# A change to a kernel

A Trainium2 kernel in raw Bass. Each change is traced through the code before it is run; then its result is given, and at the end why.

## The inputs

From the reference program:

~~~python
D_MODEL = 1024
BATCH = 1
SEQ = 1024
DEPTH = 1
CHUNK = 64
CONV_WIDTH = 3
CONV_DIM = D_MODEL // 2
CONV_GROUPS = 8
RET_HEADS = 4
RET_DIM = D_MODEL - CONV_DIM
RET_HEAD_DIM = RET_DIM // RET_HEADS
MIX_DIM = CONV_DIM + RET_DIM
IN_DIM = 3 * CONV_DIM + 4 * RET_DIM
D_FF = 4 * D_MODEL
ROPE_BASE = 10000.0
DECAY_OFFSET = 5.0
EPS = 1e-6
N_MOD = 6
A_HEADS = 8
A_HEAD_DIM = 64
A_WIDTH = A_HEADS * A_HEAD_DIM
IDX_HEADS = 4
IDX_DIM = 64
TOPK_MAX = 256
B_HEADS = 8
B_NOPE_DIM = 64
B_ROPE_DIM = 32
B_QK_DIM = B_NOPE_DIM + B_ROPE_DIM
B_V_DIM = 64
B_WIDTH = B_HEADS * B_V_DIM
Q_LORA = 256
KV_LORA = 128
ROPE_THETA = 10000.0
REL_BUCKETS = 32
REL_MAX_DIST = 128
N_BRANCHES = 2
D_FF_2 = 4 * D_MODEL
Q_BLOCK = 128
NEG_INF = -1e30
IN_SIZES = (A_WIDTH, A_HEAD_DIM, A_HEAD_DIM, IDX_HEADS * IDX_DIM, IDX_DIM, IDX_HEADS,
            Q_LORA, KV_LORA, B_ROPE_DIM, N_BRANCHES * D_MODEL)
D_IN = sum(IN_SIZES)
_drawn_inputs = setup_inputs
def setup_inputs(seed=0):
    out = dict(first_inputs(seed))
    for name, value in second_inputs(seed + 1).items():
        if name != "x":
            out[name + "_2"] = value
    return out
def setup_inputs(seed=0):
    import zlib
    import numpy as np
    out = dict(_drawn_inputs(seed))
    spreads = {}
    factors = {'b_ada': 2.948,
     'g_post_mix': 2.99,
     'g_pre_mlp': 3.041,
     'g_post_mlp': 3.231,
     'attn_norm_g_2': 6.442,
     'b_gate_2': 8.0,
     'q_latent_norm_g_2': 8.0,
     'kv_latent_norm_g_2': 8.0,
     'mlp_norm_g_2': 9.009,
     'final_norm_g_2': 7.423}
    for name, (base, spread) in spreads.items():
        noise = np.random.default_rng([zlib.crc32(name.encode()), seed]).standard_normal(out[name].shape)
        drawn = base * np.exp(spread * noise) if base else spread * noise
        out[name] = __import__('jax').numpy.asarray(drawn.astype(out[name].dtype))
    for name, factor in factors.items():
        out[name] = (out[name] * factor).astype(out[name].dtype)
    return out
~~~

## The kernel

This version passes the check below. Parts that the changes do not touch are left out, as marked.

~~~python
from contextlib import ExitStack
import numpy as np
import concourse.bass as bass
from concourse import mybir
F32 = mybir.dt.float32
F32R = mybir.dt.float32r
BF16 = mybir.dt.bfloat16
I32 = mybir.dt.int32
ALU = mybir.AluOpType
ACT = mybir.ActivationFunctionType
AX = mybir.AxisListType.X
P = 128
S = 1024
D = 1024
KC = D // P
NB = S // P
HALF = 512
DFF = 4 * D
EPS = 1e-6
RET_HEADS, RET_DIM, CHUNK = 4, 128, 64
CONV = 4
A_HEADS, A_DIM = 8, 64
IDX_HEADS, TOPK = 4, 256
B_HEADS, B_NOPE, B_ROPE, B_QK, B_V = 8, 64, 32, 96, 64
BUCKETS = 32
# ... lines 26 to 51 left out
def constants():
# ... lines 53 to 57 left out
    half = RET_DIM // 2
# ... lines 59 to 77 left out
    rep = np.zeros((P, P))
# ... lines 79 to 94 left out
CONST_AT, CONST = constants()
# ... lines 96 to 99 left out
def build(nc, x, positions, w_ada, w_in, w_out, w_fc1, w_fc2, positions_2, w_in_2, w_uq_2, w_ukv_2,
          w_branch_a_2, w_branch_b_2, w_out_2, w_ff1_2, w_ff2_2, rel_bias_2, vec, const, out):
    ctx = ExitStack()
    with ctx:
# ... lines 104 to 116 left out
        RAW = [place(f"RAW{j}", 1024) for j in range(2)]
        WHI = [place(f"WHI{j}", 1024, F32R) for j in range(2)]
        WLO = [place(f"WLO{j}", 1024, F32R) for j in range(2)]
        H0 = taken[0]
        H = place("H", KC * S, F32R)
        L0 = taken[0]
        L = place("L", KC * S, F32R)
        K0 = taken[0]
# ... lines 125 to 127 left out
        Y = place("Y", KC * S)
        X0 = taken[0]
        X = place("X", KC * S)
        IDN = place("IDN", P)
        SC = place("SC", 16)
        IDB = place("IDB", P // 2, BF16)
        TRB = place("TRB", P // 2, BF16)
# ... lines 135 to 140 left out
        ZERO = place("ZERO", 8)
        SSQ = place("SSQ", 8)
        DLT = place("DLT", 8)
        KDEC = place("KDEC", 8)
        assert Y0 % S == 0 and taken[0] <= arena_words - 16, taken[0]
        def region(name, start, words, dt=F32):
            return place(name, words, dt, at=start)
        def chunk(t, k, n=1, rows=slice(0, P)):
            return t[rows, k * S:(k + n) * S]
        XT = region("XT", Y0, 8192)
# ... lines 151 to 154 left out
        STG = region("STG", K0 + 4096, 3 * P)
# ... lines 156 to 158 left out
        SQ = [region("SQ0", K0 + 12288, S), region("SQ1", K0 + 6144, S)]
        SCALE_ROW = SQ[0][0:1, :]
        ROT_C = region("ROT_C", K0 + 7168, S)
        ROT_S = region("ROT_S", K0 + 8192, S)
        DEC = region("DEC", K0 + 9216, S)
        ACC = region("ACC", K0 + 11264, S)
        R_QR, R_KR, R_VT, R_VTOK, R_G, R_KTOK, R_QD, R_SD = [region(n, X0 + 1024 * i, S) for i, n in enumerate(
            ["R_QR", "R_KR", "R_VT", "R_VTOK", "R_G", "R_KTOK", "R_QD", "R_SD"])]
# ... lines 167 to 172 left out
        YQS, YACCS = [[half_buffers(name, e, 2 * n) for e in range(2)] for n, name in enumerate(["YQ", "YACC"])]
        N32S = [half_buffers("N32A", e, 4) + half_buffers("N32B", e, 6) for e in range(2)]
        BEHIND = [K0 + 11264 + HALF * i for i in range(4)]
        XACC = region("XACC", BEHIND[0], HALF)
# ... lines 177 to 182 stand in the diff
        AVKR = region("AVKR", X0 + 7168, S)
        SCORE_AT, n = {}, 0
        for b in range(2, NB):
# ... lines 186 to 191 left out
        KEY, FLIP, CAND, NEXT = [region(n, Y0 + 7632 + 8 * i, 8, I32) for i, n in enumerate(["KEY", "FLIP", "CAND", "NEXT"])]
        REACH = region("REACH", Y0 + 7664, 8)
# ... lines 194 to 196 left out
        RSUM = region("RSUM", Y0 + 7608, 8)
# ... lines 198 to 208 left out
        WUQ = region("WUQ", K0 + 10240, 2 * S)
        WUKV = region("WUKV", K0 + 12288, S)
# ... lines 211 to 219 left out
        AQH = region("AQH", K0 + 8192, 4 * S, F32R)
# ... lines 221 to 234 left out
        REP = region("REP", K0 + 10240, P)
        TAB = region("TAB", K0 + 10368, 8)
# ... lines 237 to 246 left out
        PS = ctx.enter_context(nc.psum_tensor("PS", [P, 8 * HALF], F32))
        def bank(b, n=1, rows=slice(0, P)):
            return PS[rows, b * HALF:(b + n) * HALF]
        xs = nc.dram_tensor("x_scratch", [P, KC * S], F32).ap()
        gs = nc.dram_tensor("gate_scratch", [16, P, S], F32).ap()
        s_const = sem("const_in")
        s_x = [sem(f"x_in{j}") for j in range(4)]
        s_dec = sem("decays_in")
        s_rot = sem("rotation_tables")
        s_raw = [sem(f"raw_in{j}") for j in range(2)]
# ... lines 257 to 259 left out
        s_dlt = sem("bias_steps_copied")
        s_gm = sem("first_modulations_ready")
        s_msum = sem("modulation_weights_added")
        s_ada = sem("modulation_group_summed")
        s_whi = sem("weight_high_part")
        s_zero = sem("zero_ready")
        s_w = sem("weight_split")
        s_mm = sem("product_done")
# ... lines 268 to 272 left out
        s_xt = sem("x_transposed")
        s_xsq = sem("x_squared")
        s_xs0, s_xnt, s_xnc = sem("x_normed"), sem("normed_x_transposed"), sem("normed_x_copied")
        s_xc = sem("x_copied")
# ... lines 277 to 290 left out
        s_hi = sem("activation_high_part")
        s_lo = sem("activation_low_part")
        s_nlo = sem("normed_low_part")
        s_dve = sem("dve_own")
# ... lines 295 to 297 left out
        s_mod = sem("modulations_ready")
# ... lines 299 to 301 left out
        s_r_q, s_r_k, s_r_qd = sem("ret_q"), sem("ret_k"), sem("ret_q_decayed")
        s_r_vT, s_r_kT = sem("ret_v_transposed"), sem("ret_k_transposed")
# ... lines 304 to 306 left out
        s_r_o, s_r_sq, s_r_og, s_ret_y = sem("ret_out"), sem("ret_squares"), sem("ret_gated"), sem("ret_done")
# ... lines 308 to 324 left out
        s_tab, s_tp = sem("bias_table_in"), sem("bias_steps_product")
# ... lines 326 to 331 left out
        ident = IDN[:, :]
        ones = SC[:, 0:1]
        eps = SC[:, 1:2]
# ... lines 335 to 340 left out
        def w_tile(w, r0, kc, c0, nc_):
            return w[r0:r0 + kc * P, c0:c0 + nc_].rearrange("(k p) n -> p k n", p=P)
        def k_n(t, kc, n):
            return t[:, 0:kc * n].rearrange("p (k n) -> p k n", k=kc)
        W_IN = []
# ... lines 346 to 354 left out
        OWNER = {}
        for w, (kind, _, _) in enumerate(W_IN):
            OWNER[w] = "act" if kind in ("xin", "v", "g") else "dve"
        W_OUT0 = len(W_IN)
# ... lines 359 to 361 left out
        def reads(w):
            who = OWNER[w]
            return (s_eva if who == "act" else s_evv), sum(OWNER[v] == who for v in range(w + 1))
        def w_bank(w):
            return 4 * (w % 2)
# ... lines 367 to 370 left out
        M1 = Counts(MLP1, sum(v == "act" for v in OWNER.values()), sum(v == "dve" for v in OWNER.values()),
# ... lines 372 to 416 left out
        def loads(w):
            return sum(DMAS.get(v, 1) for v in range(w % 2, w + 1, 2))
# ... lines 419 to 424 left out
        def half(t, k, e):
            return t[:, k * S + e * HALF:k * S + (e + 1) * HALF]
# ... lines 427 to 430 left out
        ROPE_UPS = 4
# ... lines 432 to 452 left out
        @block.sync
        def _(sp):
            sp.dma_start(IDN[:, :], const[:, 0:P]).then_inc(s_const, 16)
# ... lines 456 to 467 stand in the diff
            def load_ada(n):
                sp.wait_ge(s_msum, n - 3)
                k, c = n % KC, D * ADA_GROUPS[n // KC + 1]
                sp.dma_start(ADA[n % 4][:, :], w_ada[k * P:(k + 1) * P, c:c + D]).then_inc(s_ada_in[n % 4], 16)
            def load_w(w, src, kc, n):
# ... lines 473 to 488 stand in the diff
            sp.wait_ge(s_xc, KC)
            sp.dma_start(xs, X[:, :]).then_inc(s_xs, 16)
            n = ADA_EARLY
# ... lines 492 to 496 left out
            for w in range(2, len(W_IN)):
                load_w(w, w_tile(w_in, 0, KC, W_IN[w][2], P), KC, P)
# ... lines 499 to 502 left out
            for i in range(4):
                load_w(W_OUT0 + i, w_tile(w_out, 0, KC, i * P, P), KC, P)
            sp.wait_ge(s_xs, 16)
            sp.wait_ge(s_ret_y, RET_HEADS)
            sp.dma_start(X[:, :], xs).then_inc(s_xr, 16)
            for h in range(4, 16):
                load_w(W_OUT0 + h, w_tile(w_out, 0, KC, (h % 8) * P, P), KC, P)
            def mlp_loads(m, up, down, halved=False):
                down_v = down.rearrange("(g k p) n -> g p k n", k=4, p=P)
                def group(g, w0):
                    for i in range(8):
                        w = 8 * g + (w0 + i)
                        sp.wait_ge(s_w, w - 1)
# ... lines 516 to 521 left out
                        sp.dma_start(dst, src).then_inc(s_raw[i % 2], 16)
                if not halved:
# ... lines 524 to 527 left out
                    sp.dma_start(GAIN[:, :], vec[n:n + KC, :].rearrange("k p -> (k p)").partition_broadcast(P)).then_inc(s_gain, 16)
                    for i in range(12):
                        w = LAST.w + i
                        sp.wait_ge(s_w, w - 1)
# ... lines 532 to 535 left out
                        sp.dma_start(dst, src).then_inc(s_raw[i % 2], 16)
# ... lines 537 to 579 left out
            def load_branch(m):
# ... lines 581 to 584 left out
                sp.dma_start(k_n(RAW[w % 2], 4, 256), w_tile(src, 0, 4, 256 * c, 256)).then_inc(s_raw[w % 2], 16)
# ... lines 586 to 588 left out
            sp.wait_ge(s_mm, BR0)
# ... lines 590 to 593 left out
            sp.dma_start(POSB[:, :].bitcast(I32), positions_2.partition_broadcast(P)).then_inc(s_c4, 16)
            for dst, name in ((SEL, "sel"), (REACHED, "reach")):
                c, n = CONST_AT[name]
                sp.dma_start(dst[:, :], const[:, c:c + n]).then_inc(s_c4, 16)
# ... lines 598 to 611 left out
            for i in range(8):
                w = OUT0 + i
                if i == 2:
                    sp.wait_ge(s_mm, OUT0)
                    sp.wait_ge(s_xs, X_STORED)
                    sp.dma_start(X[:, :], xs).then_inc(s_xr, 16)
                sp.wait_ge(s_w, w - 1)
                sp.dma_start(k_n(RAW[w % 2], KC, P), w_tile(w_out_2, 0, KC, i * P, P)).then_inc(s_raw[w % 2], 16)
# ... lines 620 to 626 left out
        def _(pool):
            def split(j, w, loads, n=1024, free=True):
                pool.wait_ge(s_raw[j], 16 * loads)
                if free:
                    pool.wait_ge(s_mm, w - 1)
                nc.gpsimd.tensor_add(WHI[j][:, 0:n], RAW[j][:, 0:n], ZERO[:, 0:1].to_broadcast([P, n])).then_inc(s_whi, 1)
                pool.wait_ge(s_whi, w + 1)
# ... lines 634 to 644 stand in the diff
                    pool.wait_ge(c_ts, KC * q + k + 1)
                else:
                    pool.wait_ge(c_n32, 4 * (q - 2) + k + 1)
                pool.wait_ge(c_hi, KC * q + k + 1)
                nc.gpsimd.tensor_sub(half(L, k, e), N32S[x_side(q)][k][:, :], half(H, k, e).bitcast(F32)
                                     ).then_inc(c_lop, 1)
# ... lines 651 to 657 stand in the diff
                if w == W_OUT0 + 16:
                    chain_lows(0, 2)
            for t in range(2, 32):
                if t == 13:
# ... lines 662 to 664 left out
                low_part(M1.w + t)
            def mlp_splits(m, start, stop):
                with pool.Fori(start, stop) as g:
                    for i in range(8):
                        split(i % 2, 8 * g + (m.w + i), 4 * g + loads(m.w + i))
            pool.wait_ge(s_whi, M1.w + 32)
            mlp_splits(M1B, HEAD, GROUPS - TAIL)
            for t in range(2):
                split(t, M1T.w + t, loads(M1T.w + t))
            for t in range(2, 32):
# ... lines 675 to 678 left out
                low_part(M1T.w + t)
# ... lines 680 to 692 left out
            pool.wait_ge(s_whi, BR0)
            for w in range(BR0, MLP2):
                split(w % 2, w, loads(w))
                if w == BR0 + 1:
                    pool.wait_ge(s_tpd, 1)
                    for c in range(4):
                        hi = chunk(AQH, c)
                        nc.gpsimd.tensor_add(hi, chunk(AQP, c), ZERO[:, 0:1].to_broadcast([P, S])).then_inc(s_aqh, 1)
# ... lines 701 to 726 left out
        def _(pe):
            mm = nc.tensor.matmul
            def transpose(dst, src, n=P):
                return nc.tensor.transpose(dst, src, ident[0:n, 0:n])
            def product(w, first_of=None, ready=None, at=0):
                pe.wait_ge(s_w, w + 1)
                if w >= 2:
                    pe.wait_ge(*reads(w - 2))
                hi, lo = k_n(WHI[w % 2], KC, P), k_n(WLO[w % 2], KC, P)
                b = w_bank(w)
                for k in range(KC):
                    if first_of is not None:
                        pe.wait_ge(first_of[0], first_of[1] + k + 1)
                    if ready is not None:
                        ready(k)
                    for n, (wt, a) in enumerate(((hi, H), (hi, L), (lo, H))):
                        for t in range(2):
                            last = mm(bank(b + t), wt[:, k, :], half(a, (k + at) % KC, t),
                                      start=(k == 0 and n == 0), stop=(k == KC - 1 and n == 2))
                last.then_inc(s_mm, 1)
            def sums(r, acc, b):
                for t in range(NB):
                    last = mm(bank(b)[:, t:t + 1], acc[:, t * P:(t + 1) * P], ones, start=True, stop=True)
                last.then_inc(s_ss, 1)
            def spread(r, b):
                pe.wait_ge(s_rs, r + 1)
                for t in range(NB):
# ... lines 754 to 764 stand in the diff
                return last
            for b in range(NB):
                if b % 2 == 0:
                    pe.wait_ge(s_x[b // 2], 16)
                if b >= 2:
# ... lines 770 to 776 stand in the diff
                for t in range(2):
                    last = mm(bank(4 + t)[0:1, :], SILC[:, k:k + 1], ADA_FIRST[m % 12][:, t * HALF:(t + 1) * HALF],
                              start=(k == 0), stop=(k == KC - 1))
                last.then_inc(s_scale, 1)
                pe.wait_ge(s_xs0, k + 1)
                if k < 2:
                    pe.wait_ge(s_xc, NB - 1 + k)
# ... lines 784 to 786 left out
            def ada(g):
                pe.wait_ge(s_msum, KC * g)
                for i in range(8):
                    last = mm(bank(6)[:, 8 * g + i:8 * g + i + 1], MSUM[0 if g < 2 else 1 + g % 2][:, i * P:(i + 1) * P],
                              ones, start=True, stop=True)
                last.then_inc(s_ada, 1)
            ada(1)
            pe.wait_ge(s_scale, KC + 1)
# ... lines 795 to 800 stand in the diff
                pe.wait_ge(s_xnc, NB)
                order = [(k, j) for k in range(4) for j in range(2)] + [(k, j) for j in range(2) for k in range(4, KC)]
                for k, j in order:
                    pe.wait_ge(s_nlo, k + 1)
                    hi, lo = k_n(WHI[j], KC, P), k_n(WLO[j], KC, P)
                    for n, (wt, a) in enumerate(((hi, H), (hi, L), (lo, H))):
                        for e in range(2):
                            last = mm(bank(4 * j + e), wt[:, k, :], half(a, k, e),
# ... lines 809 to 829 stand in the diff
                    last = mm(bank(2, 2)[:, t * P:(t + 1) * P], R_KR[:, t * P:(t + 1) * P],
                              R_QR[:, t * P:(t + 1) * P], start=True, stop=True)
                last.then_inc(s_r_sc, 1)
                pe.wait_ge(s_r_ktok, h + 1)
                for t in range(NB - 1):
                    last = mm(bank(6, 2)[:, t * P:(t + 1) * P], R_KTOK[:, t * P:(t + 1) * P],
                              R_VTOK[:, t * P:(t + 1) * P], start=True, stop=True)
                last.then_inc(s_r_kv, 1)
            def ret_b(h):
# ... lines 839 to 841 left out
                for t in range(NB):
                    o = bank(2, 2)[:, t * P:(t + 1) * P]
                    last = mm(o, R_VTOK[:, t * P:(t + 1) * P], R_SD[:, t * P:(t + 1) * P],
                              start=True, stop=(t == 0))
                    if t:
                        last = mm(o, R_ST[:, (t - 1) * P:t * P], R_QD[:, t * P:(t + 1) * P],
# ... lines 848 to 850 left out
                pe.wait_ge(s_r_sq, h + 1)
                sums(1 + h, R_SQ, 6)
            for w, (kind, h, _) in enumerate(W_IN):
# ... lines 854 to 860 stand in the diff
                    ret_b(h - 1)
                if kind == "k" and h:
                    ret_c(h - 1)
                if kind == "v" and h:
# ... lines 865 to 873 stand in the diff
                pe.wait_ge(c_yac if stage == 0 else c_xac, (KC - 1) * (q + 1))
                for t in range(4):
                    last = mm(bank(3 - stage)[:, t:t + 1], acc[:, t * P:(t + 1) * P], ones, start=True, stop=True)
                last.then_inc(c_ss, 1)
            def chain_spread(q, stage):
                e = q % 2
                pe.wait_ge(c_rs, 2 * q + stage + 1)
                for t in range(4):
                    last = mm(bank(2 + stage)[:, t * P:(t + 1) * P], RS[:, 4 * e + t:4 * e + t + 1].to_broadcast([P, P]),
                              ident, start=True, stop=True)
# ... lines 884 to 896 left out
                        chain_sums(q, 1)
                    if p == 9 and k == 6:
                        chain_spread(q, 1)
# ... lines 900 to 906 stand in the diff
                    if q is not None:
                        chain_products(q, p, k)
                    for n, (wt, a) in enumerate(((hi, acts[0]), (hi, acts[1]), (lo, acts[0]))):
                        last = mm(bank(w_bank(w)), wt[:, k, :], half(a, k, e),
                                  start=(k == 0 and n == 0), stop=(k == KC - 1 and n == 2))
                last.then_inc(s_mm, 1)
            def half_down(w, e, hidden, lows=None, q=None, p=None):
                pe.wait_ge(s_w, w + 1)
                pe.wait_ge(*reads(w - 2))
                hi, lo = k_n(WHI[w % 2], 4, 256), k_n(WLO[w % 2], 4, 256)
                for k in range(4):
                    if lows is not None:
                        pe.wait_ge(s_lo, lows + k + 1)
                    for c in range(2):
                        if q is not None:
                            chain_products(q, p, 2 * k + c)
                        for n, (wt, a) in enumerate(((hi, hidden[0]), (hi, hidden[1]), (lo, hidden[0]))):
                            last = mm(bank(w_bank(w) + c), wt[:, k, c * P:(c + 1) * P], half(a, k, e),
                                      start=(k == 0 and n == 0), stop=(k == 3 and n == 2))
# ... lines 926 to 934 stand in the diff
                    pe.wait_ge(s_eva, m.act)
                    pe.wait_ge(s_evv, m.dve)
                def group(g, first, tiles=8):
                    for i in range(tiles):
                        w = 8 * g + (m.w + i)
                        pe.wait_ge(s_w, w + 1)
# ... lines 941 to 948 left out
                        if i < 4:
                            hi, lo = k_n(WHI[i % 2], KC, P), k_n(WLO[i % 2], KC, P)
                            for k in range(KC):
                                if first and i == 0:
                                    pe.wait_ge(first_of[0], first_of[1] + k + 1)
                                for n, (wt, a) in enumerate(((hi, act_hi), (hi, act_lo), (lo, act_hi))):
                                    for t in range(2):
                                        last = mm(bank(b + t), wt[:, k, :], a[:, k * S + t * HALF:k * S + (t + 1) * HALF],
                                                  start=(k == 0 and n == 0), stop=(k == KC - 1 and n == 2))
                        else:
                            hi, lo = k_n(WHI[i % 2], 4, 256), k_n(WLO[i % 2], 4, 256)
                            for k in range(4):
                                if i == 4:
                                    pe.wait_ge(s_lo, 4 * g + (m.lo + k + 1))
# ... lines 963 to 968 left out
                        last.then_inc(s_mm, 1)
# ... lines 970 to 979 left out
            def half_blocks(m, blocks, q):
                for n, (g, e) in enumerate(blocks):
                    for i in range(8):
# ... lines 983 to 985 left out
                        if i < 4:
                            ready = chain_ready(q - 1 + e) if i == 0 and n % 2 == 0 and m is M1 else None
# ... lines 988 to 1053 left out
            for u in range(UPS):
# ... lines 1055 to 1062 left out
                if u < 8:
                    at = (512, 768, 640, 896)[u] if u < ROPE_UPS else P * (u - ROPE_UPS)
                    for k in range(2):
                        wt = WUQ[:, k * S + at:k * S + at + P]
# ... lines 1067 to 1069 left out
                elif u < 12:
                    wt = WUKV[:, P * (u - 8):P * (u - 7)]
                    for t in range(2):
                        last = mm(b[:, t * HALF:(t + 1) * HALF], wt, CKVB[:, t * HALF:(t + 1) * HALF], start=True, stop=True)
                elif u < 16:
                    wt = WUKV[:, HALF:]
# ... lines 1076 to 1167 left out
            def wide(w, acts, first_of):
                pe.wait_ge(s_w, w + 1)
                pe.wait_ge(*reads(w - 2))
                hi, lo = k_n(WHI[w % 2], 4, 256), k_n(WLO[w % 2], 4, 256)
# ... lines 1172 to 1200 left out
            def last_down(j):
# ... lines 1202 to 1207 left out
                hi, lo = k_n(WHI[w % 2], 4, 256), k_n(WLO[w % 2], 4, 256)
                for k in range(4):
                    if j == 0:
                        pe.wait_ge(s_lo, LAST.lo + k + 1)
# ... lines 1212 to 1215 left out
                last.then_inc(s_mm, 1)
# ... lines 1217 to 1241 left out
        def _(act):
            A = nc.scalar.activation
            def copy_out(w, dst, fn=ACT.Copy, **kw):
                act.wait_ge(s_mm, w + 1)
                return A(dst, bank(w_bank(w), 2), fn, **kw).then_inc(s_eva, 1)
            def root(r, b, n=D):
                act.wait_ge(s_ss, r)
                act.wait_ge(s_rs, r)
                A(SS[:, :], bank(b)[:, 0:NB], ACT.Sqrt, bias=eps, scale=1.0 / n).then_inc(s_std, 1)
            act.wait_ge(s_vt, 1)
# ... lines 1252 to 1275 stand in the diff
            act.wait_ge(s_xnc, NB)
            for k in range(KC):
                A(chunk(H, k), chunk(XN, k), ACT.Identity, scale=MODA[:, k:k + 1], bias=MOD[:, 8 + k:9 + k]).then_inc(s_hi, 1)
            act.wait_ge(s_red, 1)
            A(ROT_S[:, :], CT[:, :], ACT.Sin, scale=sgn1).then_inc(s_sin, 1)
            A(ROT_C[:, :], CT[:, :], ACT.Sin, scale=0.5).then_inc(s_sin, 1)
            for w, (kind, h, _) in enumerate(W_IN):
                if kind == "xin":
                    if h:
                        act.wait_ge(*reads(w - 2))
                    copy_out(w, CX[:, :])
                elif kind == "v":
                    copy_out(w, R_VT[:, :])
# ... lines 1289 to 1312 stand in the diff
            def high_part(w):
                act.wait_ge(s_raw[w % 2], 16 * loads(w))
                act.wait_ge(s_mm, w - 1)
                A(WHI[w % 2][:, :], RAW[w % 2][:, :], ACT.Copy).then_inc(s_whi, 1)
            def chain_root(q, stage):
# ... lines 1318 to 1320 left out
                A(SS[:, 4 * e:4 * e + 4], bank(3 - stage)[:, 0:4], ACT.Sqrt, bias=eps, scale=1.0 / D).then_inc(c_std, 1)
            def chain_square(q, k):
# ... lines 1323 to 1328 left out
                A(to, half(X, k, q % 2), ACT.Square).then_inc(c_xsq, 1)
            def chain_high(q, k):
                to, full = half(H, k, q % 2), N32S[x_side(q)][k][:, :] if k < 4 else bank(6 + k % 2)
                if q < 2:
                    act.wait_ge(c_ts, KC * q + k + 1)
                    A(to, full, ACT.Copy).then_inc(c_hi, 1)
                else:
                    src = NT[k % 3][:, :] if k < 4 else full
                    act.wait_ge(c_nm, KC * q + k + 1)
                    A(to, src, ACT.Copy, scale=vcol("attn_norm_g_2", k)).then_inc(c_hi, 1)
                    if k < 4:
                        A(full, src, ACT.Copy, scale=vcol("attn_norm_g_2", k)).then_inc(c_n32, 1)
            def branch_squared(h, src):
# ... lines 1342 to 1345 left out
                A(to[:, :], src, ACT.Square).then_inc(c_ysq, 1)
# ... lines 1347 to 1359 left out
            def chain_act_long(q, p):
# ... lines 1361 to 1367 left out
                    chain_root(q, 1)
                if 9 <= p <= 12:
                    chain_high(q, 2 * p - 18)
# ... lines 1371 to 1381 stand in the diff
                    high_part(w + 2)
                A(half(Y, i, e), bank(w_bank(w)), ACT.Copy, scale=MODA[:, 8 + i:9 + i]).then_inc(s_eva, 1)
                if h >= 7:
                    chain_act_short(0, h - 8)
            chain_act_long(1, -1)
            def half_blocks(m, blocks, n0, last, chain):
                for n in range(n0, len(blocks)):
                    g, e = blocks[n]
                    for i in range(8):
                        t = 8 * n + i
                        w, u = m.w + t, 4 * n + i
                        act.wait_ge(s_mm, w + 1)
                        if t + 2 < last:
                            high_part(w + 2)
                        if i < 4:
                            if u >= 2:
                                act.wait_ge(*reads(w - 2 if i >= 2 else w - 6))
                            A(RL[i % 2][:, 0:HALF], bank(w_bank(w)), ACT.Relu).then_inc(s_h32, 1)
                            act.wait_ge(s_h32, m.f32 + u + 1)
                            A(half(FH, i, e), RL[i % 2][:, 0:HALF], ACT.Square).then_inc(s_hi, 1)
                        chain(n, i)
            half_blocks(M1, BLOCKS1, 0, 32, lambda n, i: chain_act_long(1, 8 * n + i))
            def mlp_act(m, hid_hi, between=None, start=0):
                def group(g, first):
                    for i in range(4):
                        act.wait_ge(s_mm, 8 * g + (m.w + i + 1))
# ... lines 1408 to 1411 left out
                        A(chunk(hid_hi, i), RL[i % 2][:, :], ACT.Square).then_inc(s_hi, 1)
# ... lines 1413 to 1421 left out
            act.wait_ge(s_lo, M1.lo + 8 * HEAD)
            mlp_act(M1B, FH, start=HEAD)
            def tail_act(n, i):
                e = n // 2
                if n % 2 == 1 and i >= 5:
                    for c in range(i - 5, i - 4 if i < 7 else 4):
                        act.wait_ge(*reads(M1T.w + 8 * n + 4 + c))
# ... lines 1429 to 1445 left out
            def index_relus(first, last):
                for m in range(first, last):
# ... lines 1448 to 1451 left out
                    A(RT[m % 2][:, 0:n], bank(2 + 4 * (m % 2), 2)[:, 0:n], ACT.Relu,
                      scale=float(A_DIM) ** -0.5).then_inc(s_rel, 1)
# ... lines 1454 to 1514 left out
            for u in range(ROPE_UPS, UPS):
                act.wait_ge(s_up, u + 1)
                b = bank(2 * (u % 4), 2)
                if u < 8:
                    h, scale = 2 * (u - ROPE_UPS), float(B_QK) ** -0.5
# ... lines 1520 to 1559 left out
            for n in range(128 + 3):
# ... lines 1561 to 1585 left out
                if n < 128:
# ... lines 1587 to 1594 left out
                    A(PB[n % 2][:, 0:w], bank(2 * (n % 2), 2)[:, 0:w], ACT.Exp, bias=NMX[:, n % 2:n % 2 + 1],
                      accum_out=RSUM[:, n % 8:n % 8 + 1]).then_inc(s_exp, 1)
# ... lines 1597 to 1601 left out
            for k in range(4):
                A(chunk(H, k), chunk(YA, k), ACT.Copy).then_inc(s_hi, 1)
            for k in range(KC):
                act.wait_ge(s_evv, reads(BR0 + 2 * (k // 2) + 1)[1])
                if k == 4:
                    act.wait_ge(s_mm, BR0 + 7)
                A(chunk(H, (k + 4) % KC), chunk(Y, k), ACT.Copy).then_inc(s_hi, 1)
            for i in range(8):
                act.wait_ge(*reads(OUT0 + i))
                square(KC + i, chunk(X, i))
                A(chunk(A2H, i), chunk(X, i), ACT.Copy, scale=vcol("mlp_norm_g_2", i)).then_inc(s_hi, 1)
            act.wait_ge(*added(2 * KC - 1))
            def squared_roots():
                act.wait_ge(s_bc, 7)
                A(MS2[:, :], bank(2, 2), ACT.Square).then_inc(s_ms2, 1)
            mlp_act(M2, F2H, {1: lambda: root(7, 6), 3: squared_roots})
            def final_root(t, b):
                act.wait_ge(s_ft, t + 1)
                act.wait_ge(s_rs, 8)
                A(RL[t % 2][:, :], bank(b, 2), ACT.Square, accum_out=SSQ[:, t:t + 1]).then_inc(s_sq, 1)
                act.wait_ge(s_sq, KC + t + 1)
                A(SS[:, t:t + 1], SSQ[:, t:t + 1], ACT.Sqrt, bias=ED[:, t:t + 1], scale=1.0 / D).then_inc(s_std, 1)
# ... lines 1624 to 1627 left out
        def _(dve):
            V = nc.vector
            own = [0]
            def link(ins):
                own[0] += 1
                ins.then_inc(s_dve, 1)
                dve.wait_ge(s_dve, own[0])
# ... lines 1635 to 1637 left out
            def low(src, k, first):
                dve.wait_ge(s_hi, first + k + 1)
                V.tensor_sub(chunk(L, k), src, chunk(H, k).bitcast(F32)).then_inc(s_lo, 1)
            def reduce_angle(t, tmp, inv):
                link(V.tensor_scalar(t, t, inv, None, ALU.mult))
                link(V.tensor_scalar(tmp, t, 1.0 / (2 * np.pi), MAGIC, ALU.mult, ALU.add))
# ... lines 1644 to 1654 stand in the diff
                if n % KC == 0:
                    V.tensor_copy(ACC[:, :], sq_buffer(n)[:, :]).then_inc(s_acc, 1)
                else:
                    V.tensor_add(ACC[:, :], ACC[:, :], sq_buffer(n)[:, :]).then_inc(s_acc, 1)
# ... lines 1659 to 1678 left out
            for n in range(ADA_EARLY):
                dve.wait_ge(s_xt, n + 1)
                at = slice(n * D, (n + 1) * D)
                V.tensor_scalar(XT[:, at], XT[:, at], RS[:, n:n + 1], None, ALU.mult).then_inc(s_xs0, 1)
# ... lines 1683 to 1699 left out
            for k in range(KC + 1):
                if k < KC:
                    if k >= 2:
                        dve.wait_ge(s_nlo, k - 1)
                    V.tensor_scalar(SQ[k % 2][:, :], chunk(XN, k), MODA[:, k:k + 1], MOD[:, 8 + k:9 + k], ALU.mult,
                                    ALU.add).then_inc(s_h32, 1)
                if k:
# ... lines 1707 to 1712 stand in the diff
            V.tensor_scalar(CT[:, :], CT[:, :], PI, -PI, ALU.min, ALU.max).then_inc(s_red, 1)
            dve.wait_ge(s_sin, 2)
            link(V.scalar_tensor_tensor(CT[:, :], ROT_C[:, :], -2.0, ROT_C[:, :], ALU.mult, ALU.mult))
            link(V.tensor_scalar(ROT_C[:, :], CT[:, :], 1.0, None, ALU.add))
# ... lines 1717 to 1719 left out
            def rotate(w, dst, scale, done):
                src = bank(w_bank(w), 2)
                dve.wait_ge(s_mm, w + 1)
                V.scalar_tensor_tensor(R_T[:, :], src, scale, ROT_C[:, :], ALU.mult, ALU.mult).then_inc(s_rt, 1)
                for lo in (0, 64):
                    hi = 64 - lo
                    ins = V.scalar_tensor_tensor(R_T2[lo:lo + 64, :], src[hi:hi + 64, :], scale,
                                                 ROT_S[hi:hi + 64, :], ALU.mult, ALU.mult)
                    ins.then_inc(s_rt if lo == 0 else s_evv, 1)
                dve.wait_ge(s_rt, 2 * rots[0] + 2)
                dve.wait_ge(*reads(w))
# ... lines 1731 to 1736 left out
            def ret_finish(h):
                dve.wait_ge(s_r_o, h + 1)
                dve.wait_ge(*reads(12 + 4 * h + 3))
                dve.wait_ge(s_r_sq, h + 1)
                V.tensor_tensor(R_OG[:, :], bank(2, 2), R_G[:, :], ALU.mult).then_inc(s_r_og, 1)
                recip(1 + h)
            def ret_out(h):
                dve.wait_ge(s_bc, h + 1)
                dve.wait_ge(s_r_og, h + 1)
                V.tensor_tensor(chunk(Y, CONV + h), R_OG[:, :], bank(6, 2), ALU.mult).then_inc(s_ret_y, 1)
            n_ada = ADA_EARLY
            for w, (kind, h, _) in enumerate(W_IN):
                if kind == "c":
                    dve.wait_ge(s_mm, w + 1)
                    dve.wait_ge(*reads(w - 1))
                    V.tensor_tensor(CU[:, 2:S + 2], bank(w_bank(w), 2), CX[:, :], ALU.mult).then_inc(s_evv, 1)
                    dve.wait_ge(*reads(w))
# ... lines 1754 to 1756 left out
                elif kind == "b":
                    dve.wait_ge(s_mm, w + 1)
                    V.tensor_tensor(chunk(Y, h), bank(w_bank(w), 2), CT[:, :], ALU.mult).then_inc(s_evv, 1)
# ... lines 1760 to 1862 left out
            def chain_low(q, k):
                to, hi = half(L, k, q % 2), half(H, k, q % 2).bitcast(F32)
# ... lines 1865 to 2055 left out
            def count(op):
                for b in selecting:
                    own[0] += 1
                    V.tensor_scalar(mask(b), scores(b), CAND[:, b - 2:b - 1].bitcast(F32), 0.0, op, ALU.add,
                                    accum_out=REACH[:, b - 2:b - 1]).then_inc(s_dve, 1)
# ... lines 2061 to 2109 left out
            scale = float(B_QK) ** -0.5
# ... lines 2111 to 2274 left out
~~~

## The check

Each version is built for the chip and then run in the instruction-level simulator with its race detector on. The run must end, and the outputs must be finite and agree with the reference within bounds. A version can fail by a data race, a semaphore race, a deadlock, NaN or inf, wrong values, a read of memory that it has not written, or a refusal by the build. The simulator fills memory that was never written with NaN and refuses most reads of bytes that still belong to an earlier tile.

## Change 1, to the kernel above

~~~diff
--- before.py
+++ after.py
@@ -177,6 +177,8 @@
         NT = [region(f"NT{j}", BEHIND[1 + j], HALF) for j in range(3)]
         RL = [region(f"RL{j}", K0 + 8192 + 1024 * j, S) for j in range(2)]
         FT = region("FT", K0 + 10240, S)
+        WHIX = region("WHIX", K0 + 8192, S, F32R)
+        WLOX = region("WLOX", K0 + 10240, S, F32R)
         AQP = region("AQP", X0, 4 * S)
         CQB = region("CQB", X0 + 4096, 2 * S)
         CKVB = region("CKVB", X0 + 6144, S)
@@ -456,12 +458,6 @@
             sp.dma_start(SC[:, 0:7], const[:, P:P + 7]).then_inc(s_const, 16)
             sp.dma_start(STG[0:NVA, 0:P], vec[0:NVA, :]).then_inc(s_const, 16)
             sp.dma_start(STG[0:NVB, P:2 * P], vec[NVA:NVA + NVB, :]).then_inc(s_const, 16)
-            tri = CONST_AT["tri"][0]
-            sp.dma_start(STG[:, 2 * P:3 * P], const[:, tri:tri + P]).then_inc(s_const, 16)
-            sp.dma_start(ROT_S[:, :].bitcast(I32), positions.partition_broadcast(P)).then_inc(s_rot, 16)
-            sp.dma_start(TAB[0:BUCKETS, :], rel_bias_2).then_inc(s_tab, 16)
-            c = CONST_AT["rep"][0]
-            sp.dma_start(REP[:, :], const[:, c:c + P]).then_inc(s_tab, 16)
             for j in range(4):
                 sp.dma_start(XT[:, :].rearrange("p (b d) -> p b d", b=NB)[:, 2 * j:2 * j + 2, :],
                              x.rearrange("(b p) d -> p b d", p=P)[:, 2 * j:2 * j + 2, :]).then_inc(s_x[j], 16)
@@ -473,16 +469,23 @@
                 if w >= 2:
                     sp.wait_ge(s_w, w - 1)
                 sp.dma_start(k_n(RAW[w % 2], kc, n), src).then_inc(s_raw[w % 2], 16)
-            for w in range(2):
-                load_w(w, w_tile(w_in, 0, KC, W_IN[w][2], P), KC, P)
             for m in range(2 * KC):
                 k = m // 2
+                if m in (6, 10):
+                    w = (m - 6) // 4
+                    load_w(w, w_tile(w_in, 0, KC, W_IN[w][2], P), KC, P)
                 if m >= 12 and m % 2 == 0:
                     sp.wait_ge(s_msum, k - 5)
                 elif m >= 12:
                     sp.wait_ge(s_scale, k - 5)
                 c = D * ADA_GROUPS[1 - m % 2]
                 sp.dma_start(ADA_FIRST[m % 12][:, :], w_ada[k * P:(k + 1) * P, c:c + D]).then_inc(s_ada_first[m % 12], 16)
+            tri = CONST_AT["tri"][0]
+            sp.dma_start(STG[:, 2 * P:3 * P], const[:, tri:tri + P]).then_inc(s_tab, 16)
+            sp.dma_start(TAB[0:BUCKETS, :], rel_bias_2).then_inc(s_tab, 16)
+            c = CONST_AT["rep"][0]
+            sp.dma_start(REP[:, :], const[:, c:c + P]).then_inc(s_tab, 16)
+            sp.dma_start(ROT_S[:, :].bitcast(I32), positions.partition_broadcast(P)).then_inc(s_rot, 16)
             decay = CONST_AT["decay"][0]
             sp.dma_start(DEC[:, :], const[:, decay:decay + S]).then_inc(s_dec, 16)
             sp.dma_start(KDEC[:, 0:RET_HEADS], const[:, decay + S:decay + S + RET_HEADS]).then_inc(s_dec, 16)
@@ -634,11 +637,19 @@
                 nc.gpsimd.tensor_sub(WLO[j][:, 0:n], RAW[j][:, 0:n], WHI[j][:, 0:n].bitcast(F32)).then_inc(s_w, 1)
             nc.gpsimd.memset(ZERO[:, :], 0.0).then_inc(s_zero, 1)
             pool.wait_ge(s_zero, 1)
-            for w in range(W_OUT0 + 2):
-                split(w % 2, w, w // 2 + 1, free=w >= 2)
             def low_part(w):
                 pool.wait_ge(s_whi, w + 1)
                 nc.gpsimd.tensor_sub(WLO[w % 2][:, :], RAW[w % 2][:, :], WHI[w % 2][:, :].bitcast(F32)).then_inc(s_w, 1)
+            for w in range(2):
+                low_part(w)
+            for w in range(2, W_OUT0 + 2):
+                split(w % 2, w, w // 2 + 1)
+            w = W_OUT0 + 2
+            pool.wait_ge(s_raw[w % 2], 16 * loads(w))
+            pool.wait_ge(s_mm, w - 2)
+            nc.gpsimd.tensor_add(WHIX[:, :], RAW[w % 2][:, :], ZERO[:, 0:1].to_broadcast([P, S])).then_inc(s_whi, 1)
+            pool.wait_ge(s_whi, w + 1)
+            nc.gpsimd.tensor_sub(WLOX[:, :], RAW[w % 2][:, :], WHIX[:, :].bitcast(F32)).then_inc(s_w, 1)
             def chain_low(q, k):
                 e = q % 2
                 if q < 2:
@@ -651,7 +662,7 @@
             def chain_lows(q, k):
                 chain_low(q, k)
                 chain_low(q, k + 1)
-            for w in range(W_OUT0 + 2, M1.w + 2):
+            for w in range(W_OUT0 + 3, M1.w + 2):
                 if w == W_OUT0 + 16:
                     chain_lows(0, 0)
                 low_part(w)
@@ -754,11 +765,9 @@
                     last = mm(bank(b, 2)[:, t * P:(t + 1) * P], RS[:, t:t + 1].to_broadcast([P, P]), ident,
                               start=True, stop=True)
                 last.then_inc(s_bc, 1)
-            pe.wait_ge(s_const, 80)
+            pe.wait_ge(s_const, 64)
             transpose(bank(7)[:, 0:NVA], STG[0:NVA, 0:P], NVA)
             transpose(bank(7)[:, NVA:NVA + NVB], STG[0:NVB, P:2 * P], NVB).then_inc(s_vt, 1)
-            pe.wait_ge(s_tab, 32)
-            mm(bank(6)[:, 0:8], REP[0:BUCKETS, :], TAB[0:BUCKETS, :], start=True, stop=True).then_inc(s_tp, 1)
             def block_transposed(b):
                 for k in range(KC):
                     last = transpose(bank(2 * (b % 2), 2)[:, k * P:(k + 1) * P], XT[:, b * D + k * P:b * D + (k + 1) * P])
@@ -770,7 +779,6 @@
                     pe.wait_ge(s_xc, b - 1)
                 block_transposed(b).then_inc(s_xt, 1)
             pe.wait_ge(s_silc, 1)
-            pe.wait_ge(s_dlt, 1)
             for k in range(KC):
                 m = 2 * k + 1
                 pe.wait_ge(s_ada_first[m % 12], 16 * (m // 12 + 1))
@@ -795,6 +803,8 @@
             for i in range(8):
                 last = mm(bank(6)[:, 64 + i:65 + i], SCALE_ROW[:, i * P:(i + 1) * P], ones[0:1, :], start=True, stop=True)
             last.then_inc(s_scale, 1)
+            pe.wait_ge(s_tab, 48)
+            mm(bank(6)[:, 72:80], REP[0:BUCKETS, :], TAB[0:BUCKETS, :], start=True, stop=True).then_inc(s_tp, 1)
             def opening_pair():
                 for j in range(2):
                     pe.wait_ge(s_w, j + 1)
@@ -809,21 +819,24 @@
                                       start=(k == 0 and n == 0), stop=(k == KC - 1 and n == 2))
                     if k == KC - 1:
                         last.then_inc(s_mm, 1)
+            def ret_turned(h, k):
+                if k == 3:
+                    pe.wait_ge(*reads(12 + 4 * h + 2))
+                    if h:
+                        pe.wait_ge(s_r_og, h)
+                    for t in range(NB):
+                        last = transpose(bank(2, 2)[:, t * P:(t + 1) * P], R_VT[:, t * P:(t + 1) * P])
+                    last.then_inc(s_r_vT, 1)
+                if k == 5:
+                    pe.wait_ge(s_r_k, h + 1)
+                    if h:
+                        pe.wait_ge(s_ret_y, h)
+                    else:
+                        pe.wait_ge(s_mod, 1)
+                    for t in range(NB):
+                        last = transpose(bank(6, 2)[:, t * P:(t + 1) * P], R_KR[:, t * P:(t + 1) * P])
+                    last.then_inc(s_r_kT, 1)
             def ret_a(h):
-                pe.wait_ge(*reads(12 + 4 * h + 2))
-                if h:
-                    pe.wait_ge(s_r_og, h)
-                for t in range(NB):
-                    last = transpose(bank(2, 2)[:, t * P:(t + 1) * P], R_VT[:, t * P:(t + 1) * P])
-                last.then_inc(s_r_vT, 1)
-                pe.wait_ge(s_r_k, h + 1)
-                if h:
-                    pe.wait_ge(s_ret_y, h)
-                else:
-                    pe.wait_ge(s_mod, 1)
-                for t in range(NB):
-                    last = transpose(bank(6, 2)[:, t * P:(t + 1) * P], R_KR[:, t * P:(t + 1) * P])
-                last.then_inc(s_r_kT, 1)
                 pe.wait_ge(s_r_q, h + 1)
                 pe.wait_ge(s_r_vtok, h + 1)
                 for t in range(NB):
@@ -854,7 +867,7 @@
                 if w == 0:
                     opening_pair()
                 elif w >= 2:
-                    product(w)
+                    product(w, ready=(lambda k, h=h: ret_turned(h, k)) if kind == "g" else None)
                 if w in ADA_SUMMED_AFTER:
                     ada(ADA_SUMMED_AFTER[w])
                 if kind == "q" and h:
@@ -865,9 +878,36 @@
                     spread(h, 6)
                 if kind == "g":
                     ret_a(h)
+            def first_tiles(j, k, terms):
+                w = W_OUT0 + j
+                hi, lo = k_n(WHI[w % 2], KC, P), k_n(WLO[w % 2], KC, P)
+                if k == 0 and 0 in terms:
+                    pe.wait_ge(s_w, w + 1)
+                    pe.wait_ge(*reads(w - 2))
+                pe.wait_ge(s_hi, KC + k + 1)
+                if 1 in terms:
+                    pe.wait_ge(s_lo, k + 1)
+                for n in terms:
+                    wt, a = ((hi, H), (hi, L), (lo, H))[n]
+                    last = mm(bank(w_bank(w)), wt[:, k, :], half(a, k, 0),
+                              start=(k == 0 and n == 0), stop=(k == KC - 1 and n == 2))
+                if k == KC - 1:
+                    last.then_inc(s_mm, 1)
+            for k in range(3):
+                for j in range(2):
+                    first_tiles(j, k, (0, 2))
             ret_b(RET_HEADS - 1)
+            for j in range(2):
+                first_tiles(j, 3, (0, 2))
             ret_c(RET_HEADS - 1)
+            for k in range(3):
+                for j in range(2):
+                    first_tiles(j, k, (1,))
             spread(RET_HEADS, 6)
+            first_tiles(0, 3, (1,))
+            first_tiles(1, 3, (1,))
+            for j, k in ((0, 4), (0, 5), (0, 6), (1, 4), (1, 5), (0, 7), (1, 6), (1, 7)):
+                first_tiles(j, k, (0, 1, 2))
             def chain_sums(q, stage):
                 e = q % 2
                 acc = YACCS[y_side(q)][e] if stage == 0 else XACC
@@ -900,7 +940,8 @@
             def half_up(w, e, acts, ready=None, q=None, p=None):
                 pe.wait_ge(s_w, w + 1)
                 pe.wait_ge(*reads(w - 2))
-                hi, lo = k_n(WHI[w % 2], KC, P), k_n(WLO[w % 2], KC, P)
+                hi, lo = (WHIX, WLOX) if w == W_OUT0 + 2 else (WHI[w % 2], WLO[w % 2])
+                hi, lo = k_n(hi, KC, P), k_n(lo, KC, P)
                 for k in range(KC):
                     if ready is not None:
                         ready(k)
@@ -926,9 +967,8 @@
                 last.then_inc(s_mm, 1)
             def chain_ready(q):
                 return lambda k: pe.wait_ge(*((c_lop, 4 * q + k + 1) if k < 4 else (c_lod, 4 * q + k - 3)))
-            for h in range(16):
-                half_up(W_OUT0 + h, h // 8, (H, L), (lambda k: pe.wait_ge(s_lo, k + 1)) if h == 0 else None,
-                        0 if h >= 8 else None, h - 8)
+            for h in range(2, 16):
+                half_up(W_OUT0 + h, h // 8, (H, L), None, 0 if h >= 8 else None, h - 8)
             def mlp_products(m, acts, hidden, first_of, between=None):
                 (act_hi, act_lo), (hid_hi, hid_lo) = acts, hidden
                 if first_of is not None:
@@ -1252,24 +1292,25 @@
             A(VEC[:, 0:NVA + NVB], bank(7)[:, 0:NVA + NVB], ACT.Copy).then_inc(s_vec, 1)
             act.wait_ge(s_vec, 1)
             A(SILC[:, :], VEC[:, 0:8], ACT.Silu).then_inc(s_silc, 1)
+            A(ACC[:, 0:1], ones, ACT.Sqrt, bias=eps, scale=1.0 / D)
             def block_copied(to, b):
                 return A(to[:, :].rearrange("p (k s) -> p k s", k=KC)[:, :, b * P:(b + 1) * P],
                          bank(2 * (b % 2), 2).rearrange("p (k s) -> p k s", k=KC), ACT.Copy)
-            for b in range(NB + 1):
-                if b < NB:
-                    if b % 2 == 0:
-                        act.wait_ge(s_x[b // 2], 16)
-                    if b >= 2:
-                        act.wait_ge(s_xsq, b - 1)
-                    A(SQ[b % 2][:, :], XT[:, b * D:(b + 1) * D], ACT.Square, accum_out=SSQ[:, b:b + 1]).then_inc(s_xsq, 1)
-                if b:
-                    act.wait_ge(s_xt, b)
-                    block_copied(X, b - 1).then_inc(s_xc, 1)
+            for b in range(NB):
+                if b % 2 == 0:
+                    act.wait_ge(s_x[b // 2], 16)
+                if b >= 2:
+                    act.wait_ge(s_xsq, b - 1)
+                A(SQ[b % 2][:, :], XT[:, b * D:(b + 1) * D], ACT.Square, accum_out=SSQ[:, b:b + 1]).then_inc(s_xsq, 1)
             act.wait_ge(s_xsq, NB)
             A(SS[:, :], SSQ[:, :], ACT.Sqrt, bias=eps, scale=1.0 / D).then_inc(s_std, 1)
             for b in range(NB):
                 act.wait_ge(s_xnt, b + 1)
                 block_copied(XN, b).then_inc(s_xnc, 1)
+                if b in (4, 6):
+                    w = (b - 4) // 2
+                    act.wait_ge(s_raw[w], 16)
+                    A(WHI[w][:, :], RAW[w][:, :], ACT.Copy).then_inc(s_whi, 1)
             act.wait_ge(s_scale, KC)
             A(SCALE_ROW, bank(4, 2)[0:1, :], ACT.Copy).then_inc(s_scale, 1)
             act.wait_ge(s_gm, 2)
@@ -1289,24 +1330,23 @@
                 elif kind == "g":
                     if h:
                         act.wait_ge(s_r_og, h)
-                    copy_out(w, R_G[:, :], ACT.Silu)
                     act.wait_ge(s_r_vT, h + 1)
                     A(R_VTOK[:, :], bank(2, 2), ACT.Copy).then_inc(s_r_vtok, 1)
                     act.wait_ge(s_r_kT, h + 1)
                     act.wait_ge(s_dec, 32)
                     A(R_KTOK[:, :], bank(6, 2), ACT.Copy, scale=KDEC[:, h:h + 1]).then_inc(s_r_ktok, 1)
+                    copy_out(w, R_G[:, :], ACT.Silu)
                     if h == RET_HEADS - 1:
                         act.wait_ge(s_mm, W_OUT0)
-                        for k in range(4):
+                        act.wait_ge(s_ret_y, RET_HEADS - 1)
+                        for k in range(KC - 1):
                             A(chunk(H, k), chunk(Y, k), ACT.Copy).then_inc(s_hi, 1)
                     act.wait_ge(s_r_o, h + 1)
                     A(R_SQ[:, :], bank(2, 2), ACT.Square).then_inc(s_r_sq, 1)
                     act.wait_ge(s_ss, 1 + h)
                     A(SS[:, :], bank(6)[:, 0:NB], ACT.Sqrt, bias=eps, scale=1.0 / RET_DIM).then_inc(s_std, 1)
-            for k in range(4, KC):
-                if k == KC - 1:
-                    act.wait_ge(s_ret_y, RET_HEADS)
-                A(chunk(H, k), chunk(Y, k), ACT.Copy).then_inc(s_hi, 1)
+            act.wait_ge(s_ret_y, RET_HEADS)
+            A(chunk(H, KC - 1), chunk(Y, KC - 1), ACT.Copy).then_inc(s_hi, 1)
             def square(n, src):
                 act.wait_ge(*added(n - 2))
                 A(sq_buffer(n)[:, :], src, ACT.Square).then_inc(s_sq, 1)
@@ -1371,11 +1411,11 @@
                     chain_high(q, 2 * p - 17)
             act.wait_ge(s_lo, KC)
             act.wait_ge(s_mod, 1)
-            act.wait_ge(s_whi, W_OUT0 + 2)
+            act.wait_ge(s_whi, W_OUT0 + 3)
             for h in range(16):
                 w, e, i = W_OUT0 + h, h // 8, h % 8
                 act.wait_ge(s_mm, w + 1)
-                if i < 7:
+                if 0 < h and i < 7:
                     high_part(w + 2)
                 branch_squared(h, bank(w_bank(w)))
                 if i == 7:
@@ -1644,11 +1684,10 @@
                 link(V.tensor_scalar(tmp, tmp, MAGIC, None, ALU.subtract))
                 for c in TWO_PI:
                     link(V.scalar_tensor_tensor(t, tmp, -c, t, ALU.mult, ALU.add))
-            dve.wait_ge(s_tp, 1)
-            V.tensor_copy(DLT[:, :], bank(6)[:, 0:8]).then_inc(s_dlt, 1)
-            dve.wait_ge(s_const, 80)
-            link(V.tensor_copy(IDB[:, :], ident))
-            link(V.tensor_copy(TRB[:, :], STG[:, 2 * P:3 * P]))
+            for b in range(NB):
+                dve.wait_ge(s_xt, b + 1)
+                V.tensor_copy(X[:, :].rearrange("p (k s) -> p k s", k=KC)[:, :, b * P:(b + 1) * P],
+                              bank(2 * (b % 2), 2).rearrange("p (k s) -> p k s", k=KC)).then_inc(s_xc, 1)
             def add_square(n):
                 dve.wait_ge(s_sq, n + 1 - KC)
                 dve.wait_ge(*added(n - 1))
@@ -1707,6 +1746,11 @@
                     dve.wait_ge(s_h32, k)
                     dve.wait_ge(s_hi, k)
                     V.tensor_sub(chunk(L, k - 1), SQ[(k - 1) % 2][:, :], chunk(H, k - 1).bitcast(F32)).then_inc(s_nlo, 1)
+            dve.wait_ge(s_tp, 1)
+            V.tensor_copy(DLT[:, :], bank(6)[:, 72:80]).then_inc(s_dlt, 1)
+            dve.wait_ge(s_tab, 48)
+            link(V.tensor_copy(IDB[:, :], ident))
+            link(V.tensor_copy(TRB[:, :], STG[:, 2 * P:3 * P]))
             dve.wait_ge(s_rot, 16)
             link(V.tensor_copy(CT[:, :], ROT_S[:, :].bitcast(I32)))
             reduce_angle(CT[:, :], ROT_C[:, :], inv1)
~~~

### Trace

1. Hunks in order.
- Regions: `WHIX` at K0+8192 and `WLOX` at K0+10240, 1024 words each, F32R.
- SP: the tri, `ROT_S`, `TAB`, `REP` loads move after the ada loop; tri now counts on `s_tab`; `load_w(0)`, `load_w(1)` move into the loop at m=6, 10.
- Pool: tiles 0, 1 get only `low_part`; tile `W_OUT0+2` splits into `WHIX`/`WLOX`; the later loop starts at `W_OUT0+3`.
- PE: `s_const` 80→64; the `s_tp` matmul moves to `bank(6)[:, 72:80]` behind `s_tab>=48`; the `s_dlt` wait goes; `ret_turned` runs inside the "g" products; `first_tiles` replaces `half_up` for h=0, 1; `half_up` picks `WHIX`.
- ACT: an added Sqrt into `ACC[:, 0:1]`; the X copies leave; high parts of tiles 0, 1; the "g" copy is reordered; H copies are regrouped; `s_whi` wait +3; `high_part` skipped for h=0.
- DVE: takes the X copies (`s_xc`); the `DLT`, `IDB`, `TRB` copies move later.

2. Counts. `s_const` keeps four DMAs (`IDN`, `SC`, two `STG`): 64. `s_tab` has tri, `TAB`, `REP`: 48. Both waits are full totals. `s_xc` still reaches 8, all from DVE. `s_whi` takes 1, 2 from ACT (b=4, 6), and Pool's `split(2)` increments it only after `low_part(1)` waited for 2. ACT's next increment follows `act.wait_ge(s_whi, W_OUT0 + 3)`. The counts match.

3. Do the moved DMAs overwrite live data? `REP` is K0+10240..10368, `TAB` 10368..10376, `ROT_S` 8192..9216, tri 4352..4480. The place of `ADA_FIRST` is left out. `DEC` at K0+9216 is loaded at the same point, and these loads only move later. SP at m=12 waits `s_msum>=1`, at m=13 `s_scale>=1`; neither needs `s_tab` now, since the `s_dlt` wait and the early `s_tp` matmul are gone. No cycle arises on SP.

4. Moving the X copies to DVE. PE block b waits `s_xc>=b-1`, DVE waits `s_xt>=b+1`: b=0 needs 1, b=7 needs 8, with PE needing 6. DVE's in-place scaling of `XT` follows `s_xt`, and `RS` follows `s_std`, after all eight squares. ACT touches no bank 0-3 until `s_xnt`, which PE gives after `s_xc>=NB-1+k`. Banks 0-3 have one user at a time.

5. The added `A(ACC[:, 0:1], ones, ACT.Sqrt, bias=eps, ...)` has no increment. `ones` and `eps` are in `SC`, loaded before `s_vt` (PE waited `s_const>=64`). `ACC` is K0+11264, clear of `STG`, `SQ0` (12288), `REP`, `TAB`. Later writers (`add_square`, `XACC`) come after waits on later ACT increments, and the Trainium skill's PSUM — Partial Sum Buffer says the ScalarE queue is strict FIFO. Whether an `ADA_FIRST` or `MSUM` buffer lies at K0+11264 is left out.

6. Bank 6, the moved `s_tp` matmul. PE issues `ada(1)`, the eight matmuls into columns 64..71 ending in `last.then_inc(s_scale, 1)` (count 10 = 8 + ACT's copy + this one), then waits only `s_tab>=48` and writes columns 72..79. Question: who reads bank 6 after `s_scale` reaches 10? The modulations in columns 8..15 and 64..71 must be read by an engine to give `s_gm` (ACT waits `s_gm>=2`), and that read can only start after the increment. PE has no wait on that reader before the new matmul, so the write and the read are unordered in one bank. The same PSUM page says a write and a read by two engines in one bank and quadrant collide even on disjoint columns. The reading lines (DVE 1683-1699) are left out, so the reader's wait is not confirmed; the diff does not alter those lines, and before the change DVE waited for `s_tp` ahead of them, so they likely do not wait on `s_tp`. Data is not spoiled: `start=True` clears bits only, and every group in bank 6 is a single matmul.

7. The moved `DLT` copy reads bank 6 after `s_tp>=1` and after the `s_nlo` loop. No PE wait on `s_dlt` is printed any more. The next PE write to bank 6 is `ada(g)` at `ADA_SUMMED_AFTER`, behind `s_msum>=KC*g`; the later `s_msum` adds stand on DVE in the `W_IN` loop (`n_ada = ADA_EARLY`), after the copy. That closes it through `s_msum`, provided DVE makes those increments; the line is left out.

8. `ret_turned`. W_OUT0 = 12+16 = 28; "g" tiles are w = 15, 19, 23, 27, odd, so `w_bank` = 4 and the open group lives in banks 4, 5. The transposes write banks 2-3 and 6-7, so no bits of the open group are cleared. At k=3, `reads(14+4h)` is ACT's `R_VT` copy, needing `s_mm>=w`, already given. At k=5, `s_r_k>=h+1` comes from the rotate of tile w-2, `s_ret_y>=h` from `ret_out(h-1)` after `spread(h, 6)`, issued at "v". ACT's `R_VTOK` and `R_KTOK` copies now precede `copy_out(w)` and wait only on `s_r_vT`, `s_r_kT`, given inside the product. `R_VTOK` is rewritten after `s_r_vT`, which PE issues after `ret_b(h-1)`. `ret_a` keeps `s_r_vtok` and `s_r_ktok`. No cycle.

9. `first_tiles`. Tiles 28, 29 use banks 0 and 4; `ret_b`, `ret_c`, `spread` use 2-3 and 6-7. Waits at k=0: `s_w>=29, 30`, `reads(26)`, `reads(27)` (the `R_G` copy, before the H copies). ACT's H copies wait `s_mm>=28` and `s_ret_y>=3`, both given earlier, and bring `s_hi` to 15. k=0..3 need `s_hi` 9..12. Start falls on (k=0, n=0), issued first per tile; stop on (7, 2), last. Each k gets terms 0, 1, 2 once. `s_mm` rises at (0,7), then (1,7): 29, 30. The term-1 waits `s_lo>=1..3` come before `spread(4, 6)`; if DVE's lows stood after `ret_out(3)`, which needs that spread, PE would stop. The DVE order is left out.

10. `WHIX`/`WLOX`. w=30: Pool waits `s_raw[0]>=16*loads(30)` and `s_mm>=28`, the end of product 27. `WHIX` covers `ROT_S` exactly. Its last reader is the rotate of tile 25; product 27 waited `reads(25)`, the `s_evv` increment on that rotate's last `ROT_S` read. Closed by that wait. `WLOX` covers `REP`, `TAB` (read by PE long before) and `FT`; whether `CT`, `CX`, `R_T` or `R_ST` live there is left out. SP's load of tile 30 waits `s_w>=29`; `half_up(30)` waits `s_w>=31`. `high_part(31)` at h=1 waits `s_mm>=30`, freeing `WHI[1]`; `high_part(32)` waits `s_mm>=31`. `RL[0]` rewrites K0+8192 only after `s_mm>=M1.w+1`.

11. Weighing. Counts, accumulation groups and the printed waits hold; no space is added. The riskiest access is the matmul into `bank(6)[:, 72:80]`, which no printed line orders against the reader of the modulations in that bank. The aliasing of `WLOX`, `WHIX` and `ACC[:, 0:1]` with unprinted regions ranks next, the `s_lo` cycle last. The forecast is a data race on bank 6, with a pass the main alternative.

Verdict before the run: it fails with a data race (chance of passing: 42 in 100).

### Result

The version failed with a data race.

~~~text
PsumBankConflict: PSUM bank conflict (core 0): DVE READ(PS) and the earlier PE WRITE(PS) both use PSUM bank 6, partitions 0-31, and nothing orders them: the earlier instruction is PE instruction #163 and engine DVE is only synchronized with PE instructions through #162.
Prior Instruction I-1921 :  PE Matmult wait:S[bias_table_in]>=48 out=[dt.float32@PS_set+3144:[[4096, 128], [1, 8]]] in=[dt.float32@TAB_210_set:[[8, 32], [1, 8]], dt.float32@REP_209_set:[[128, 32], [1, 128]]] start_tensor_calc=True stop_tensor_calc=True tile_size=(32, 128) tile_position=(0, 0)  update:S[bias_steps_product]++1
Current Instruction I-16150 : DVE TensorTensor wait:S[modulation_group_summed]>=1 out=[dt.float32@MOD_65_set:[[48, 128], [1, 8]]] in=[dt.float32@PS_set+3136:[[4096, 128], [1, 8]], dt.float32@VEC_64_set+16:[[144, 128], [1, 8]]] op=AluOpType.add  update:S[dve_own]++1
~~~

## Trying a fix

Step 6 found this. PE #163 is the moved matmul, 3144 being bank 6 column 72; DVE reads 3136, column 64, into `MOD`. PE lacks a wait on that read. `s_gm` at 2, likely raised by DVE after its bank 6 reads, supplies it.

~~~diff
--- before.py
+++ after.py
@@ -804,4 +804,5 @@
                 last = mm(bank(6)[:, 64 + i:65 + i], SCALE_ROW[:, i * P:(i + 1) * P], ones[0:1, :], start=True, stop=True)
             last.then_inc(s_scale, 1)
+            pe.wait_ge(s_gm, 2)
             pe.wait_ge(s_tab, 48)
             mm(bank(6)[:, 72:80], REP[0:BUCKETS, :], TAB[0:BUCKETS, :], start=True, stop=True).then_inc(s_tp, 1)
~~~

ACT reads `MODA` and `MOD` behind the same `s_gm` count, so both bank 6 reads likely precede it. DVE needs only `s_scale` and earlier results there, and its `s_tp` wait stands later, so no cycle should arise. The later `DLT` copy stays ahead of `ada(2)` through `s_msum`. What the first fault may hide weighs more: `WLOX` over unprinted regions, and the early `s_lo` waits before `spread(4, 6)`. Chance of passing: 66 in 100.

The patched version passed the check.

The run confirms that waiting for `s_gm` at 2 orders the bank 6 accesses; it was not run on a chip. That DVE raises `s_gm` after those reads, and what DVE needs first, were guesses at left-out lines. This cures the fault, giving up the matmul's overlap with the modulation reads. The opening products already wait on `s_nlo`, so the matmul could also stand after them; that version was not run. The `WLOX` and `s_lo` doubts raised no error.

## Why change 1 failed

The rule comes from the Trainium skill's PSUM — Partial Sum Buffer: two engines in one bank and quadrant collide even on disjoint columns, with status 1004 and mostly wrong read data, so a chip is exposed if the matmul meets the read. Before the change this matmul stood ahead of the modulation matmuls in PE's order, and `pe.wait_ge(s_dlt, 1)` held later bank 6 writes behind the `DLT` copy.

The trace in hindsight. Step 6 decided it. The reader's lines were left out, so the step inferred a reader, and the message confirms one. Its clause "Data is not spoiled" holds only for the accumulation: on a chip a read that collides mostly returns wrong data.

One clause of step 8 is false: the `R_VTOK` and `R_KTOK` copies do not wait only on `s_r_vT` and `s_r_kT`. The printed code also has `act.wait_ge(s_r_og, h)` before the first (for h above 0) and `act.wait_ge(s_dec, 32)` before the second. This did not bear on the failure.

Steps 3, 5, 7, 9 and 10 rested partly on left-out lines. The patched version adds one wait on PE and keeps `WHIX`, `WLOX`, the `ACC[:, 0:1]` write, the `s_lo` order and the `DLT` read in bank 6. Its pass clears those doubts, step 7's order included, in the simulator, not on a chip.

To carry over. When a matmul is moved into spare columns of a PSUM bank, check whether any earlier increment lets another engine read or write that bank in the same quadrant at the same time. Disjoint columns do not separate the two accesses; a wait, another bank or another quadrant does.
